# A change to a kernel

A Trainium2 kernel in raw Bass. Each change is traced through the code before it is run; then its result is given, and at the end why.

## The inputs

From the reference program:

~~~python
D_MODEL = 1024
BATCH = 1
SEQ = 256
DEPTH = 1
N_BRANCH = 4
BRANCH_W = D_MODEL // 2
DN_HEADS = 4
DN_DK = BRANCH_W // DN_HEADS
DN_DV = BRANCH_W // DN_HEADS
DN_CHUNK = 64
CONV_W = 4
GM_GROUPS = 4
GM_CH = BRANCH_W // GM_GROUPS
GM_CHUNK = 128
SW_HEADS = 8
SW_KV_HEADS = 2
SW_HD = BRANCH_W // SW_HEADS
SW_WINDOW = 128
SW_BLOCK = 128
MEM_LEN = 256
XM_HEADS = 4
XM_HD = BRANCH_W // XM_HEADS
EPS = 1e-6
NEG_INF = -1e30
IN_SPLITS = [
    3 * BRANCH_W,
    BRANCH_W,
    DN_HEADS,
    DN_HEADS,
    2 * BRANCH_W,
    BRANCH_W,
    SW_HEADS * SW_HD,
    SW_KV_HEADS * SW_HD,
    SW_KV_HEADS * SW_HD,
    BRANCH_W,
    XM_HEADS * XM_HD,
    BRANCH_W,
    N_BRANCH * D_MODEL,
]
D_IN = sum(IN_SPLITS)
DEPTH_2 = 2
N_MIXERS = 2
RMS_EPS = 1e-6
FFN_HIDDEN = 2816
Q_BLOCK = 128
NEG = -1e30
MLA_HEADS = 16
MLA_Q_LORA = 384
MLA_KV_LORA = 256
MLA_NOPE = 64
MLA_ROPE = 32
MLA_V = 64
ROPE_THETA = 10000.0
NSA_HEADS = 16
NSA_GROUPS = 4
NSA_QK = 64
NSA_V = 64
def setup_inputs(seed=0):
    out = dict(first_inputs(seed))
    for name, value in second_inputs(seed + 1).items():
        if name != "x":
            out[name + "_2"] = value
    return out
def setup_inputs(seed=0):
    import zlib
    import numpy as np
    out = dict(_drawn_inputs(seed))
    spreads = {}
    factors = {'norm_mem': 5.956,
     'sinks': 6.086,
     'ffn_norm_a_2': 8.0,
     'mix_norm_2': 8.0,
     'ffn_norm_b_2': 8.0,
     'final_norm_2': 32.648,
     'mla_q_norm_2': 8.0,
     'mla_kv_norm_2': 8.0,
     'nsa_cmp_pos_k_2': 22.44,
     'nsa_cmp_pos_v_2': 30.912,
     'rel_bias_2': 4.884}
    for name, (base, spread) in spreads.items():
        noise = np.random.default_rng([zlib.crc32(name.encode()), seed]).standard_normal(out[name].shape)
        drawn = base * np.exp(spread * noise) if base else spread * noise
        out[name] = __import__('jax').numpy.asarray(drawn.astype(out[name].dtype))
    for name, factor in factors.items():
        out[name] = (out[name] * factor).astype(out[name].dtype)
    return out
~~~

## The kernel

This version passes the check below. Parts that the changes do not touch are left out, as marked.

~~~python
import numpy as np
from contextlib import ExitStack
import concourse.bass as bass
from concourse import mybir
F32 = mybir.dt.float32
F32R = mybir.dt.float32r
ALU = mybir.AluOpType
ACT = mybir.ActivationFunctionType
AX = mybir.AxisListType
P = 128
S = 256
TT = S // P
D = 1024
KC = D // P
TW = 2048
CW = TW // KC
SLOTS = 3
EPS = 1e-6
NEG = -1e30
FFN = 2816
FT = FFN // CW
BW = 512
NBR = 4
DN_H = 4
SW_H, SW_KV, SW_D, SW_WIN = 8, 2, 64, 128
XM_H = 4
MLA_H, MLA_QL, MLA_KVL, MLA_N, MLA_R, MLA_V = 16, 384, 256, 64, 32, 64
NSA_H, NSA_G, NSA_D = 16, 4, 64
NSA_R = NSA_H // NSA_G
CMP_L, CMP_ST = 32, 16
NCMP = (S - CMP_L) // CMP_ST + 1
BUCKETS = 32
PAIRS = TT * DN_H
BRANCH = [3, 1, 2, 0]
FIRST = [[f"gate{BRANCH[0]}{half}{g}" for g in range(2)] for half in range(2)]
FIRST_UP = [f"up{BRANCH[0]}{half}" for half in range(2)]
def plan():
    t = ["mk0", "mk1", "mv0", "mv1"]
    t += ["xmq0", "xmq1", "xmz0", "xmz1"]
    t += ["swq0", "swq1", "swkv", "swz0", "swz1"]
    t += ["gmv0", "gmv1", "gmu0", "gmu1", "gmz0", "gmz1"]
    t += ["ba"] + [f"dn{j}" for j in range(6)]
    t += [FIRST[0][0], FIRST[0][1], FIRST_UP[0], FIRST[1][0], FIRST[1][1], "dnz0", "dnz1", FIRST_UP[1]]
    for n in BRANCH[1:]:
        for half in range(2):
            t += [f"gate{n}{half}0", f"gate{n}{half}1", f"up{n}{half}"]
    t += [f"out{j}" for j in range(4)]
    t += ffn_names(0)
    t += ["mlain0", "mlain1", "mlain2"] + [f"uq{j}" for j in range(4)] + ["uk", "uv"]
    t += [f"mlao{j}" for j in range(4)]
    t += ffn_names(1) + ffn_names(2)
    t += ["nkc", "nvc", "nq0", "ng", "nq1", "nq2", "nq3", "nks", "nvs", "nkw", "nvw"]
    t += [f"nsao{j}" for j in range(4)]
    t += ffn_names(3)
    return t + ["pad"]
def ffn_names(f):
    t = [f"f{f}g0", f"f{f}u0"]
    for i in range(1, FT):
        t += [f"f{f}g{i}", f"f{f}u{i}", f"f{f}d{i - 1}"]
    return t + [f"f{f}d{FT - 1}"]
PLAN = plan()
USED = {"ba": KC * P, "ng": KC * P, "uq0": 1536, "uq1": 1536, "uq2": 1536, "uq3": 1536}
TILE = {n: i for i, n in enumerate(PLAN)}
NT = len(PLAN)
PLAIN = [n for n in PLAN if n[0] not in "fu" and n[:4] != "gate" and n != "pad"]
UNIT = {n: i for i, n in enumerate(PLAIN)}
VEC = {}
_at = 0
for _n, _w in (("pre", 8), ("mem", 8), ("fa0", 8), ("fa1", 8), ("mx0", 8), ("mx1", 8), ("fb0", 8),
               ("fb1", 8), ("qn", 3), ("kvn", 2), ("conv", 48)):
    VEC[_n] = _at
    _at += _w
# ... lines 73 to 87 stand in the diff
def constants():
    j = np.arange(P)[:, None]
    i = np.arange(P)[None, :]
    con = np.zeros((P, NCON), np.float32)
    def put(name, a):
        con[:, CON[name]:CON[name] + a.shape[1]] = a
    put("ident", (i == j) * 1.0)
    put("upto", (j <= i) * 1.0)
    put("before", (j < i) * 1.0)
    put("ones", np.ones((P, P)))
    dist = P + j - np.arange(2 * P)[None, :]
    put("causal", np.where(dist >= 0, 0.0, NEG))
    put("window", np.where((dist >= 0) & (dist < SW_WIN), 0.0, NEG))
    put("rowok", (j + P * np.arange(TT)[None, :] >= CMP_L - 1) * 1.0)
    half = MLA_R // 2
    inv = np.float32(10000.0) ** (-np.arange(half, dtype=np.float32) * np.float32(2.0) / MLA_R)
    ang = np.arange(S, dtype=np.float32)[None, :] * inv[:, None].astype(np.float32)
    rope = np.zeros((P, S), np.float32)
    rope[64:96] = np.tile(np.cos(ang), (2, 1))
    rope[96:112], rope[112:128] = -np.sin(ang), np.sin(ang)
    put("rope", rope)
    level = np.zeros((P, LEVELS, P), np.float32)
    for n in range(LEVELS):
        s = 1 << n
        level[:, n] = (j // (2 * s) == i // (2 * s)) & (i % (2 * s) >= s) & (j % (2 * s) < s)
    dist = np.arange(2 * S) - S
    n = np.maximum(dist, 0)
    exact = BUCKETS // 2
    large = exact + (np.log(np.maximum(n, 1).astype(np.float32) / exact) / np.float32(np.log(128 / exact))
                     * (BUCKETS - exact)).astype(np.int32)
    bucket = np.where(n < exact, n, np.minimum(large, BUCKETS - 1))
    hot = np.zeros((BUCKETS + 1, 2 * S), np.float32)
    hot[bucket, np.arange(2 * S)] = 1.0
    hot[BUCKETS] = dist < 0
    return con, level.reshape(P, LEVELS * P), hot
def lay_out(a):
    def cols(w, c0, n=CW):
        k = w.shape[0] // P
        return w[:, c0:c0 + n].reshape(k, P, n).transpose(1, 0, 2).reshape(P, k * n)
    def narrow(w, c0, n):
        return cols(np.concatenate([w[:, c0:c0 + n], np.zeros((D, P - n), np.float32)], axis=1), 0, P)
    w_in = a["w_in"][0]
    mkv = a["w_mem_kv"][0]
    win_m, wuq, wukv = a["mla_w_in_2"][0], a["mla_w_uq_2"][0], a["mla_w_ukv_2"][0]
    win_n = a["nsa_w_in_2"][0]
    o_qkv, o_z, o_b = 0, 1536, 2048
    o_uv = o_b + 2 * DN_H
    o_gz = o_uv + 1024
    o_sq = o_gz + 512
    o_sk = o_sq + 512
    o_sz = o_sk + 256
    o_xq = o_sz + 512
    o_xz = o_xq + 512
    o_g = o_xz + 512
    stream = np.zeros((NT, P, TW), np.float32)
    def put(name, t):
        stream[TILE[name], :, :t.shape[1]] = t
    for j in range(2):
        rows = slice(512 * j, 512 * j + 512)
        put(f"mk{j}", cols(mkv, CW * j))
        put(f"mv{j}", cols(mkv[rows], BW, 512))
        for name, o in (("xmq", o_xq), ("swq", o_sq), ("gmu", o_uv), ("gmz", o_gz)):
            put(f"{name}{j}", cols(w_in, o + CW * j))
        for name, o in (("xmz", o_xz), ("swz", o_sz), ("gmv", o_uv + BW), ("dnz", o_z)):
# ... lines 152 to 154 left out
    for j in range(6):
        put(f"dn{j}", cols(w_in, o_qkv + CW * j))
    for n in range(NBR):
# ... lines 158 to 169 left out
            put(f"f{f}g{i}", cols(g, CW * i))
            put(f"f{f}u{i}", cols(u, CW * i))
            put(f"f{f}d{i}", cols(d[CW * i:CW * (i + 1)], 0, D))
    put("mlain0", cols(win_m, 0))
    put("mlain1", cols(win_m, CW))
    rope = win_m[:, 640:672]
    last = np.concatenate([win_m[:, 512:640], np.zeros((D, 64), np.float32), rope, rope[:, 16:],
                           rope[:, :16]], axis=1)
    put("mlain2", cols(last, 0))
    q = wuq.reshape(MLA_QL, MLA_H, MLA_N + MLA_R)
    q = np.concatenate([q, q[:, :, 80:96], q[:, :, 64:80]], axis=2).reshape(MLA_QL, MLA_H * P)
    for j in range(4):
        put(f"uq{j}", cols(q, 512 * j, 512))
    kv = wukv.reshape(MLA_KVL, MLA_H, 2, 64)
    put("uk", cols(np.ascontiguousarray(kv[:, :, 0]).reshape(MLA_KVL, D), 0, D))
    put("uv", cols(np.ascontiguousarray(kv[:, :, 1]).reshape(MLA_KVL, D), 0, D))
    for n, name in enumerate(("nkc", "nvc", "nks", "nvs", "nkw", "nvw")):
        put(name, cols(win_n, D + CW * n))
    put("ng", narrow(win_n, 2560, 3 * NSA_H))
    vec = np.zeros((P, NVEC), np.float32)
    for name, v in (("pre", a["norm_pre"][0]), ("mem", a["norm_mem"][0]), ("fa0", a["ffn_norm_a_2"][0]),
                    ("fa1", a["ffn_norm_a_2"][1]), ("mx0", a["mix_norm_2"][0]), ("mx1", a["mix_norm_2"][1]),
                    ("fb0", a["ffn_norm_b_2"][0]), ("fb1", a["ffn_norm_b_2"][1]),
                    ("qn", a["mla_q_norm_2"][0]), ("kvn", a["mla_kv_norm_2"][0]),
                    ("conv", a["conv_w"][0])):
        v = v.reshape(-1, P).T
        vec[:, VEC[name]:VEC[name] + v.shape[1]] = v
    row = np.zeros((P, NROW), np.float32)
    for name, v in (("onorm", a["dn_norm"][0]), ("gmn", a["gm_norm"][0]), ("bs", a["spatial_b"][0].reshape(-1)),
                    ("dtb", np.tile(a["dt_bias"][0], TT)), ("alog", np.tile(a["a_log"][0], TT)),
                    ("sink", a["sinks"][0])):
        row[:, ROW[name]:ROW[name] + v.shape[0]] = v[None, :]
    con, level, hot = constants()
    con[:, CON["gains"]:CON["gains"] + NVEC] = vec
    tok = lambda v: v[0].reshape(TT, P, D).transpose(1, 0, 2)
    blk = lambda w: w[0].reshape(CMP_L // 2, P, P).transpose(1, 0, 2).reshape(P, TW)
    pos = lambda p: p[0].reshape(CMP_L // 2, P).T
    tbl = np.full((BUCKETS + 1, NSA_H), NEG, np.float32)
    tbl[:BUCKETS] = a["rel_bias_2"]
    arrays = {
        "stream": stream, "x": tok(a["x"]), "mem": tok(a["mem"]), "row": row, "con": con,
        "level": level, "hot": hot,
        "spatial": a["spatial_w"][0].transpose(1, 0, 2), "bucket_bias": tbl,
        "post": np.broadcast_to(a["norm_post"][0], (P, D)),
        "final": np.broadcast_to(a["final_norm_2"], (P, D)),
        "w1": np.stack([blk(a["nsa_cmp_w1_k_2"]), blk(a["nsa_cmp_w1_v_2"])], axis=1),
        "w2": np.stack([a["nsa_cmp_w2_k_2"][0], a["nsa_cmp_w2_v_2"][0]], axis=1),
        "pos": np.stack([pos(a["nsa_cmp_pos_k_2"]), pos(a["nsa_cmp_pos_v_2"])], axis=1),
    }
    return {k: np.ascontiguousarray(v, dtype=np.float32) for k, v in arrays.items()}
def build(nc, A, out):
    ctx = ExitStack()
    with ctx:
        def sb(name, shape, dt=F32):
            return ctx.enter_context(nc.sbuf_tensor(name, shape, dt))
        def sem(name):
            return ctx.enter_context(nc.semaphore(name))
        raw = [sb(f"raw{i}", [P, TW]) for i in range(SLOTS)]
        high = [sb(f"high{i}", [P, TW], F32R) for i in range(SLOTS)]
        low = [sb(f"low{i}", [P, TW], F32R) for i in range(SLOTS)]
        x = sb("x", [P, TT, D])
        xs = sb("xs", [P, TT, D])
        nt = sb("nt", [P, 2, KC, S], F32R)
        nth, ntl = nt[:, 0], nt[:, 1]
# ... lines 234 to 248 stand in the diff
        ps = [ctx.enter_context(nc.psum_tensor(f"ps{i}", [P, 512], F32)) for i in range(4)]
        gate_ps = ctx.enter_context(nc.psum_tensor("ps4", [P, 1024], F32))
        up_ps = ctx.enter_context(nc.psum_tensor("ps6", [P, 1024], F32))
        ps += [b[:, 512 * i:512 * i + 512] for b in (gate_ps, up_ps) for i in range(2)]
        line = nc.dram_tensor("bias_by_distance", (NSA_H, 2 * S), F32).ap()
        def carve(memory, sizes, base=0):
            got, at = {}, base
            for name, size in sizes:
                got[name] = memory[:, at:at + size]
                at += size
            assert at <= memory.shape[1], (at, sizes)
            return got
        def c_(name, w):
            return con[:, CON[name]:CON[name] + w]
        ident, upto, before, ones = (c_(n, P) for n in ("ident", "upto", "before", "ones"))
        causal, window = c_("causal", 256), c_("window", 256)
        used_small = [0]
        def tiny(w):
            used_small[0] += w
            assert used_small[0] <= 1000
            return small[:, used_small[0] - w:used_small[0]]
        def r3(ap, a):
            return ap.rearrange("p (a b) -> p a b", a=a)
        def vcol(name, c):
            return vec[:, VEC[name] + c:VEC[name] + c + 1]
        def rowof(name, w):
            return row[:, ROW[name]:ROW[name] + w]
        at_buf = carve(scr, [("s", 1024), ("p", 1024)])
        at_s = [at_buf["s"][:, 0:512], at_buf["s"][:, 512:1024], xs[:, 0, 0:512]]
        at_p = [at_buf["p"][:, 512 * i:512 * i + 512] for i in range(2)]
# ... lines 279 to 285 stand in the diff
        ml = carve(scr, [("buf", 2048), ("q", 4096), ("k", 4096), ("v", 2048), ("y", 2048)])
        mlc = carve(late, [("rot", 512), ("kr", 512)], 1280)
        mls = carve(late, [("kv", 512), ("kvn", 512), ("diag", 512)], 4352)
        mlb = carve(scr, [("sq", 1280), ("rows", 512)])
        ch_ = yth.rearrange("p n k s -> p (n k) s")[:, 4:9]
        cl_ = ytl.rearrange("p n k s -> p (n k) s")[:, 0:5]
        ns = carve(scr, [("buf", 2048), ("q", 2048), ("ks", 2048), ("vs", 512), ("vw", 512), ("xk", 1280),
                         ("xv", 1280), ("bias", 4096)])
        ns_xk_at = 2048 + 2048 + 2048 + 512 + 512
        ns["kw"] = scr[:, ns_xk_at:ns_xk_at + 2048]
        nl = carve(late, [("w1", 4096), ("y", 2048), ("vc", 1024)])
        nt_ = carve(late, [("hot", 512), ("tbl", 16), ("line", 512)], 4096)
        sems = {}
        def s_(name):
            if name not in sems:
                sems[name] = ctx.enter_context(nc.semaphore(name))
            return sems[name]
        raw_here = [s_(f"raw_here{i}") for i in range(SLOTS)]
        w_high, w_low, w_used = s_("w_high"), s_("w_low"), s_("w_used")
        bank_done = [s_("bank_done0"), s_("bank_done1")]
        def val(base, i):
            return base if i is None else i[0] * i[1] + base
        def by(i, step):
            return None if i is None else (i, step)
        def split_high(act, t, i=None):
            act.wait_ge(raw_here[t % SLOTS], val(16 * (t // SLOTS + 1), by(i, 16)))
            if t >= SLOTS:
                act.wait_ge(w_used, val(t - SLOTS + 1, by(i, SLOTS)))
            n = TW if i is not None else USED.get(PLAN[t], TW)
            nc.scalar.activation(high[t % SLOTS][:, 0:n], raw[t % SLOTS][:, 0:n], ACT.Copy).then_inc(w_high, 1)
        def split_low(dve, t, i=None):
            dve.wait_ge(w_high, val(t + 1, by(i, SLOTS)))
            n = TW if i is not None else USED.get(PLAN[t], TW)
            nc.vector.tensor_tensor(low[t % SLOTS][:, 0:n], raw[t % SLOTS][:, 0:n],
                                    high[t % SLOTS][:, 0:n].bitcast(F32), ALU.subtract).then_inc(w_low, 1)
        def plain_free(name):
            return UNIT[name] // 2
        def bank_of(name):
            return 4 + UNIT[name] % 2
        class Chain:
            def __init__(self, eng, name):
                self.eng, self.sem, self.n = eng, s_(name), 0
            def mark(self, ins):
                ins.then_inc(self.sem, 1)
                self.n += 1
            def link(self, ins):
                self.mark(ins)
                self.eng.wait_ge(self.sem, self.n)
            def join(self):
                self.eng.wait_ge(self.sem, self.n)
        as3 = lambda ap, n: ap.rearrange("p (t c) -> p t c", t=n)
        NTM, NTY = (nt_m[:, 0], nt_m[:, 1]), (nt_y[:, 0], nt_y[:, 1])
        TURNS = {
            "mem": (xs, 8, "mem") + NTM, "pre": (xs, 8, "pre", nth, ntl),
            "ym": (as3(xm["y"], TT), 4, None, yth[:, 0], ytl[:, 0]),
            "yc": (as3(sw["y"], TT), 4, None, yth[:, 2], ytl[:, 2]),
            "ya": (as3(dn["kt"], TT), 4, None, yth[:, 3], ytl[:, 3]),
            "mly": (as3(ml["y"], TT), 8, None) + NTY,
            "nsy": (as3(nl["y"], TT), 8, None) + NTY,
        }
        turn_at, n_ = {}, 0
        for name, spec in TURNS.items():
            turn_at[name] = n_
            n_ += (spec[1] + 1) // 2
# ... lines 350 to 355 left out
        def pe_turn(pe, name, waits={}):
            src = TURNS[name][0]
            for b, count, chunks in turn_banks(name):
                if b in waits:
                    pe.wait_ge(*waits[b])
                for c in chunks:
                    for t in range(TT):
                        at = 256 * (c - 2 * b) + P * t
                        last = nc.tensor.transpose(turn_bank(name, b)[:, at:at + P], src[:, t, P * c:P * c + P], ident)
# ... lines 365 to 408 left out
        norm_src = {"mem": scr[:, 0:TT * D].rearrange("p (t c) -> p t c", t=TT)}
# ... lines 410 to 460 left out
        def pe_norm(pe, name):
            n = SCALED.index(name)
            for t in range(TT):
                pe.wait_ge(norm_scaled, TT * n + t + 1)
                for b, _, chunks in turn_banks(name):
                    for c in chunks:
                        at = 256 * (c - 2 * b) + P * t
                        last = nc.tensor.transpose(ps[b][:, at:at + P], xs[:, t, P * c:P * c + P], ident)
# ... lines 469 to 473 left out
        diag = scr[:, SCR - 512:SCR - 256].rearrange("p (t c) -> p t c", t=TT)
        root_row = scr[:, SCR - 256:SCR]
# ... lines 476 to 482 left out
        def pe_late_turn(pe, name, t, chunks, part):
            pe.wait_ge(x_ready, updated(NORM_OF[name], part))
            for c in chunks:
                ins = nc.tensor.transpose(late_bank(name, c)[:, P * t:P * t + P], x[:, t, P * c:P * c + P], ident)
# ... lines 487 to 501 left out
        def pool_late_root(pool, ch, name):
# ... lines 503 to 509 left out
            for t in range(TT):
                nc.gpsimd.tensor_scalar(diag[:, t, :], ident, norm_rs[name][:, t:t + 1], 1.0, ALU.mult, ALU.mult)\
# ... lines 512 to 514 left out
        def pe_late_root(pe, name):
# ... lines 516 to 519 left out
            for t in range(TT):
                last = nc.tensor.matmul(root_bank(name)[:, P * t:P * t + P], ones, diag[:, t, :], start=True, stop=True)
# ... lines 522 to 564 left out
        def pe_plain(pe, name, kind, after=None, acts=NT_):
# ... lines 566 to 646 left out
        for h in range(XM_H):
            UNITS.append(dict(q=xm["q"][:, S * h:S * h + S], k=xm["k"][:, S * h:S * h + S],
                              v=[r3(xm["v"], TT)[:, t, P * h:P * h + P] for t in range(TT)],
                              d=P, causal=False, mask=None, scale=P ** -0.5))
        for h in range(SW_H):
            kv = h // (SW_H // SW_KV)
            UNITS.append(dict(q=sw["q"][:, S * (h // 2):S * (h // 2) + S], k=padded(sw["k"], kv, h % 2),
                              v=[r3(sw["v"], TT)[:, t, 64 * kv:64 * kv + 64] for t in range(TT)],
                              d=64, causal=True, mask=window, scale=SW_D ** -0.5))
        for h in range(MLA_H):
            UNITS.append(dict(q=r3(ml["q"], MLA_H)[0:96, h, :], k=r3(ml["k"], MLA_H)[0:96, h, :],
                              v=[r3(ml["v"], TT)[:, t, 64 * h:64 * h + 64] for t in range(TT)],
                              d=64, causal=True, mask=causal, scale=None))
        for kk, vv in (("ks", "vs"), ("kw", "vw")):
            for h in range(NSA_H):
                g = h // NSA_R
                UNITS.append(dict(q=ns["q"][:, S * (h // 2):S * (h // 2) + S], k=padded(ns[kk], g, h % 2),
                                  v=[r3(ns[vv], TT)[:, t, 64 * g:64 * g + 64] for t in range(TT)],
                                  d=64, causal=True, mask=r3(ns["bias"], NSA_H)[:, h, ::-1], scale=NSA_D ** -0.5))
# ... lines 666 to 675 left out
        def cols_of(u, t):
            return slice(0, 256) if t == 1 else slice(256, 384 if u["causal"] else 512)
# ... lines 678 to 683 left out
        def pe_y(pe, name, c):
# ... lines 685 to 687 left out
            for t in range(TT):
                at = 256 * (c % 2) + P * t
                last = nc.tensor.transpose(y_bank(name, b)[:, at:at + P], src[:, t, P * c:P * c + P], ident)
# ... lines 691 to 723 left out
        def pe_units(pe, first, n, lead, ready, fill=None, y=None):
            def scores(a):
                u = UNITS[a]
                if a >= 2:
                    pe.wait_ge(at_max if u["causal"] and UNITS[a - 2]["causal"] else at_exp, a - 1)
# ... lines 729 to 733 left out
            def turn_probs(a):
# ... lines 735 to 738 left out
                for c in range(0, cols_of(u, 0).stop, P):
                    last = nc.tensor.transpose(ps[2 + a % 2][:, c:c + P], at_s[a % 3][:, c:c + P], ident)
# ... lines 741 to 755 left out
            for a in range(first, first + n + 3):
# ... lines 757 to 760 left out
                if fill and a == first + n + 1:
                    fill(0)
                if first <= a - 2 < first + n:
                    turn_probs(a - 2)
                if fill and a == first + n + 2:
                    fill(1)
# ... lines 767 to 784 left out
        def act_units(act, first, n, lead, sinks=False, y=None, splits=()):
            for a in range(first, first + n + 2):
# ... lines 787 to 790 left out
                if a < first + n:
# ... lines 792 to 797 left out
                    src = at_s[b] if u["causal"] else ps[a % 2]
                    if sinks:
                        nc.scalar.activation(at_sinkexp[r], at_nm[r], ACT.Exp,
                                             bias=row[:, ROW["sink"] + a - first:ROW["sink"] + a - first + 1])
# ... lines 802 to 814 left out
        def dve_units(dve, ch, first, n, evac, lead, sinks=False, y=None, weigh=None, splits=()):
            for a in range(first, first + n + 4):
# ... lines 817 to 826 left out
                if a < first + n:
# ... lines 828 to 831 left out
                    if u["causal"]:
                        for t in (1, 0):
                            c = cols_of(u, t)
                            m = u["mask"] if t == 1 else u["mask"][:, P:2 * P]
                            ch.mark(nc.vector.tensor_tensor_reduce(at_s[b][:, c], ps[a % 2][:, c], m, 1.0, -3e38,
                                                                   ALU.add, ALU.max, at_mx[r][:, t:t + 1]))
                    else:
                        for t in (1, 0):
                            ch.mark(nc.vector.tensor_reduce(at_mx[r][:, t:t + 1], ps[a % 2][:, cols_of(u, t)],
                                                            AX.X, ALU.max))
                if e >= first and sinks:
                    dve.wait_ge(ch.sem, small_done)
                    ch.mark(nc.vector.reciprocal(at_inv[re], at_sum[re]))
                elif e >= first and weigh:
                    dve.wait_ge(ch.sem, small_done)
                    ch.mark(weigh(e, at_inv[re]))
                ch.join()
                if e >= first:
                    dve.wait_ge(at_out, e + 1)
                    evac(e, ps[6 + e % 2], at_inv[re]).then_inc(at_read, 1)
                if a < first + n:
                    if sinks:
                        ins = nc.vector.tensor_scalar(at_nm[r], at_mx[r], -u["scale"],
                                                      neg_sink[:, a - first:a - first + 1], ALU.mult, ALU.min)
                    elif u["scale"] is None:
                        ins = nc.vector.tensor_tensor(at_nm[r], at_mx[r], q_negscale, ALU.mult)
                    else:
                        ins = nc.vector.tensor_scalar(at_nm[r], at_mx[r], -u["scale"], None, ALU.mult)
                    ins.then_inc(at_max, 1)
                b, off = divmod(a - (first + n - 2 * KC) - 10, 4)
                if y and off == 0 and b >= 0:
                    dve_y(dve, y, b)
            for name in splits:
                dve_step(dve, name)
            if y:
                dve_y(dve, y, 3)
        def bc(ap, n):
            return ap.unsqueeze(2).broadcast_to([ap.shape[0], ap.shape[1], n])
        def rep(ap, n):
            return ap.unsqueeze(1).broadcast_to([ap.shape[0], n, ap.shape[1]])
        zeroed, mixer_root = s_("zeroed"), s_("mixer_root")
        ZEROED = ["sw_k", "conv", "ks", "xk", "xv", "vc", "cmp", "kw"]
        MIXERS = ["gm", "dn_in", "dn_out"]
        def zeroed_here(eng, name):
            eng.wait_ge(zeroed, ZEROED.index(name) + 1)
        def mixer_root_here(eng, name):
            eng.wait_ge(mixer_root, MIXERS.index(name) + 1)
        out_written = s_("out_written")
        first_here = [s_(f"first_here{b}") for b in range(3)]
        first_high, first_low = s_("first_high"), s_("first_low")
        mem_here, ident_here, x_here, row_here = [s_("mem_here0"), s_("mem_here1")], s_("ident_here"), s_("x_here"), \
            s_("row_here")
        def act_step(act, name):
            if TILE[name] + 2 < NT:
                split_high(act, TILE[name] + 2)
        def dve_step(dve, name):
            if TILE[name] + 2 < NT:
                split_low(dve, TILE[name] + 2)
        sw_turned, sw_v = s_("sw_turned"), s_("sw_v")
        sw_vt = xm["q"][:, 0:S]
        gm_loaded, gm_sum, gm_vn, gm_wturned, gm_wmask, gm_mixed, gm_y, gm_high, gm_low = (
            s_("gm_" + n) for n in ("loaded", "sum", "vn", "wturned", "wmask", "mixed", "y",
                                    "high", "low"))
        gm_ss, gm_ms, gm_rs = tiny(TT), tiny(TT), tiny(TT)
        d_ba = tiny(16)
        d_beta, d_z, d_az, d_l, d_sp, d_ea, d_g, d_egc, d_dm, d_ekd = (tiny(PAIRS) for _ in range(10))
        d_gc = tiny(16)
        d_ss, d_ms, d_rs = tiny(16), tiny(16), tiny(16)
# ... lines 900 to 906 stand in the diff
        d_E, d_Es, d_Lm = (dn["cact"][:, 1024 * n:1024 * n + 1024] for n in range(3))
        d_L, d_A = dn["kb"], dn["qt"]
        d_Lms = [d_Lm, d_Es]
        d_u, d_wt, d_S, d_vn = (dn["cact"][:, a:b] for a, b in ((0, 1024), (1024, 1536), (1536, 2048),
                                                              (2048, 2560)))
        d_qg = dn["cin"][:, 2048:2560]
        d_kbt = xs[:, 0, :]
        d_level = xs[:, 1, 0:LEVELS * P].rearrange("p (l i) -> p l i", l=LEVELS)
        d_sz = late[:, 6144:7168]
        heads = lambda ap: ap.rearrange("p (t h d) -> p t h d", t=TT, h=DN_H)
        pair = lambda ap, n: ap[:, P * n:P * n + P]
        (dn_conv, dn_act, dn_turn, dn_tok, dn_sum, dn_ready, dn_fm, dn_fa, dn_fd, dn_absz,
         dn_exps, dn_g, dn_gcs, dn_gcd, dn_egs, dn_diff, dn_ed, dn_kk, dn_la, dn_lm, dn_p, dn_pc, dn_y,
         dn_t, dn_u, dn_uc, dn_wc, dn_o0, dn_sc, dn_ws, dn_vnd, dn_o1, dn_osum, dn_out,
         dn_level, dn_tap0, dn_bas) = (
            s_("dn_" + n) for n in ("conv", "act", "turn", "tok", "sum", "ready", "fm", "fa", "fd",
                                    "absz", "exps", "g", "gcs", "gcd", "egs", "diff", "ed", "kk", "la",
                                    "lm", "p", "pc", "y", "t", "u", "uc", "wc", "o0", "sc", "ws", "vnd", "o1",
                                    "osum", "out", "level", "tap0", "bas"))
        kn_ = lambda t: [tok[:, t, 4 + h, :] for h in range(DN_H)]
        qn_ = lambda t: [tok[:, t, h, :] for h in range(DN_H)]
        DN_TURNS = [
            (kn_(0), dn["kt"][:, 0:512], 0), (kn_(1), dn["kt"][:, 512:1024], 1),
            (qn_(0), dn["qt"][:, 0:512], 2), (qn_(1), dn["qt"][:, 512:1024], 3),
            ([pair(dn["kb"], h) for h in range(4)], d_kbt[:, 0:512], 6),
            ([pair(dn["kb"], 4 + h) for h in range(4)], d_kbt[:, 512:1024], 7),
            ([pair(d_qg, h) for h in range(4)], dn["qgt"], 0),
        ]
        def attention_evac(y, first, d, z=None):
            def evac(a, o, inv):
                h = a - first
                for t in range(TT):
                    c = slice(d * h, d * h + d)
                    if z is None:
                        last = nc.vector.tensor_scalar(y[:, t, c], o[:, d * t:d * t + d], inv[:, t:t + 1], None,
                                                       ALU.mult)
                    else:
                        last = nc.vector.scalar_tensor_tensor(out=y[:, t, c], in0=o[:, d * t:d * t + d],
                                                              scalar=inv[:, t:t + 1], in1=z[:, t, c],
                                                              op0=ALU.mult, op1=ALU.mult)
                return last
            return evac
        ff_gcross, ff_ucross, ff_gsum, ff_usum, ff_gnorm, ff_gate, ff_h, ff_hhigh, ff_hlow, ff_quarter = (
            s_("ff_" + n) for n in ("gcross", "ucross", "gsum", "usum", "gnorm", "gate", "h", "hhigh", "hlow",
                                    "quarter"))
        def halves(banks):
            b = banks.rearrange("p (j half s) -> p j half s", j=2, half=2)
            return b[:, :, 0, :], b[:, :, 1, :]
        hth_last, htl_last = nth[:, KC - 2:KC, :], ntl[:, KC - 2:KC, :]
        QUARTERS = [(tt, half) for half in range(2) for tt in range(TT)]
        def quarters(follow):
            return QUARTERS if follow else [(tt, half) for tt in range(TT) for half in range(2)]
        def pe_ffn(pe, f, follow=None):
            tb = TILE[f"f{f}g0"]
            n0 = FT * f
            name = f"f{f}"
            def first_gate():
                weights_here(pe, tb)
                if f:
                    pe.wait_ge(ff_gsum, n0)
                w = slot(tb, KC, CW)
                before_ = {"f0": ("out2", "out3"), "f1": ("mlao2", "mlao3"), "f3": ("nsao2", "nsao3")}.get(name)
                j0 = bank_of(before_[0]) - 4 if before_ else 0
                ready = 4
# ... lines 971 to 1201 left out
        mg_sig, mg_mul, mg_add, mg_high, mg_low, mg_post = (
            s_("mg_" + n) for n in ("sig", "mul", "add", "high", "low", "post"))
# ... lines 1204 to 1206 left out
        def act_merged(act, n):
            a, b = MERGED[n]
            act.wait_ge(mg_add, 4 * (NBR - 1) - 2 + n)
# ... lines 1210 to 1232 left out
        def pe_merge_up(pe, n, half, i=None):
# ... lines 1234 to 1238 left out
            ys = (yth[:, n, :, :], ytl[:, n, :, :]) if i is None else \
                tuple(y[:, bass.ds(i + n, 1), :, :].rearrange("p o k s -> p (o k) s") for y in (yth, ytl))
# ... lines 1241 to 1243 left out
        first = [late[:, 2048:3072], dn["tok"][:, 0:1024]]
# ... lines 1245 to 1250 left out
        def pe_first_up(pe, half, b):
            t = TILE[FIRST_UP[half]]
            weights_here(pe, t)
            for c in (2 * b, 2 * b + 1):
                last = by_feature(ps[6 + b][:, S * (c % 2):S * (c % 2) + S], slot(t, 4, 512), P * c,
                                  (yth[:, 0], ytl[:, 0]), 4)
# ... lines 1257 to 1323 left out
        rope_ = c_("rope", S)
# ... lines 1325 to 1335 left out
        w2s = sb("w2s", [P, 2, 64])
        poss = sb("poss", [P, 2, CMP_L // 2])
# ... lines 1338 to 1354 left out
        final_gain = scr[:, 4096:4096 + D]
        def finished(q):
            return scr[:, 6144 + 512 * q:6656 + 512 * q]
# ... lines 1358 to 1361 left out
        def _(sp):
            sp.dma_start(norm_src["mem"][:, 0, :], A["mem"][:, 0, :]).then_inc(mem_here[0], 16)
            sp.dma_start(con[:, 0:CON["upto"]], A["con"][:, 0:CON["upto"]]).then_inc(ident_here, 16)
# ... lines 1365 to 1371 left out
            sp.dma_start(con[:, CON["upto"]:NCON], A["con"][:, CON["upto"]:NCON]).then_inc(row_here, 16)
# ... lines 1373 to 1387 left out
        def _(pool):
# ... lines 1389 to 1402 left out
            nc.gpsimd.memset(cin[:, :, 0:3], 0.0).then_inc(zeroed, 1)
# ... lines 1404 to 1420 left out
            for n, root in enumerate([norm_rs["mx0"][:, t:t + 1] for t in range(TT)]
                                     + [m_rs[:, TT + t:TT + t + 1] for t in range(TT)]):
                nc.gpsimd.tensor_scalar(m_diag[:, n, :], ident, root, 1.0, ALU.mult, ALU.mult).then_inc(ml_diag, 1)
# ... lines 1424 to 1457 left out
        def _(act):
# ... lines 1459 to 1540 left out
            nc.scalar.activation(yth[:, 1], r3(gm["sq"], 4), ACT.Copy).then_inc(gm_high, 1)
# ... lines 1542 to 1545 left out
            for j in range(6):
                name = f"dn{j}"
                act_step(act, name)
                if j == 3:
                    act.wait_ge(dn_absz, 1)
                    nc.scalar.activation(r3(d_beta, TT), r3(d_ba, TT)[:, :, 0:DN_H], ACT.Sigmoid).then_inc(dn_exps, 1)
                    nc.scalar.activation(d_ea, rowof("alog", PAIRS), ACT.Exp).then_inc(dn_exps, 1)
                    ch.link(nc.scalar.activation(d_l, d_az, ACT.Exp, scale=-1.0))
                    nc.scalar.activation(d_l, d_l, ACT.Ln, bias=one_col).then_inc(dn_exps, 1)
                bank_read(name, nc.scalar.activation(cin[:, 2 * j:2 * j + 2, 3:3 + S], r3(read_bank(act, name), 2),
                                                     ACT.Copy))
                wait_bank(act, name)
                for c in (2 * j, 2 * j + 1):
                    last = nc.scalar.activation(cact[:, c, :], cin[:, c, 0:S], ACT.Copy, scale=vcol("conv", c))
                last.then_inc(dn_tap0, 1)
                if j:
                    act.wait_ge(dn_conv, j)
                    nc.scalar.activation(cact[:, 2 * j - 2:2 * j, :], cact[:, 2 * j - 2:2 * j, :], ACT.Silu)\
                        .then_inc(dn_act, 1)
            act.wait_ge(dn_conv, 6)
            nc.scalar.activation(cact[:, 10:12, :], cact[:, 10:12, :], ACT.Silu).then_inc(dn_act, 1)
# ... lines 1567 to 1569 left out
            for c in range(2 * DN_H):
                last = nc.scalar.activation(dn["cin"][:, 1024 + P * c:1024 + P * c + P], tok[:, 1, c, :], ACT.Square,
# ... lines 1572 to 1609 left out
            with act.Fori(0, NBR - 3) as i:
# ... lines 1611 to 1726 left out
        def _(dve):
# ... lines 1728 to 1749 left out
            ch.mark(nc.vector.tensor_scalar(neg_sink, rowof("sink", SW_H), -1.0, None, ALU.mult))
# ... lines 1751 to 1777 left out
            for t in range(TT):
                c = slice(512 * t, 512 * t + 512)
                nc.vector.scalar_tensor_tensor(out=gm["v"][:, c], in0=gm["v"][:, c], scalar=gm_rs[:, t:t + 1],
                                               in1=rowof("gmn", 512), op0=ALU.mult, op1=ALU.mult)\
# ... lines 1782 to 1785 left out
            for g in range(4):
                last = nc.vector.tensor_tensor(pair(gm["wt"], g), pair(ps[0], g), upto, ALU.mult)
# ... lines 1788 to 1793 left out
            bs = r3(rowof("bs", 512), 4)
            for b in range(2):
                for t in range(TT):
                    src = ps[1 + b].rearrange("p (g t c) -> p g t c", g=2, t=TT)[:, :, t, :]
                    dst = gm["sq"].rearrange("p (g t c) -> p g t c", g=4, t=TT)[:, 2 * b:2 * b + 2, t, :]
                    ch.mark(nc.vector.tensor_tensor(dst, src, bs[:, 2 * b:2 * b + 2, :], ALU.add))
# ... lines 1800 to 1802 left out
            nc.vector.tensor_tensor(ytl[:, 1], r3(gm["sq"], 4), yth[:, 1].bitcast(F32), ALU.subtract)\
# ... lines 1804 to 1806 left out
            for j in range(6):
                name = f"dn{j}"
                dve_step(dve, name)
                dve.wait_ge(dn_tap0, j + 1)
                if j == 1:
                    dve.wait_ge(dn_bas, 1)
                    ch.link(nc.vector.tensor_copy(d_ba, ps[3][:, 0:16]))
                    ch.link(nc.vector.tensor_tensor(r3(d_z, TT), r3(d_ba, TT)[:, :, DN_H:2 * DN_H],
                                                    r3(rowof("dtb", PAIRS), TT), ALU.add))
# ... lines 1816 to 1823 left out
                for tap in range(1, 4):
                    for c in (2 * j, 2 * j + 1):
                        w = vcol("conv", 12 * tap + c)
                        ins = nc.vector.scalar_tensor_tensor(out=cact[:, c, :], in0=cin[:, c, tap:tap + S],
                                                             scalar=w, in1=cact[:, c, :], op0=ALU.mult,
# ... lines 1829 to 1835 left out
            for j in range(6):
                dve.wait_ge(dn_turn, j + 1)
                nc.vector.tensor_copy(tok[:, :, 2 * j:2 * j + 2, :],
# ... lines 1839 to 1841 left out
            sqb = dn["cin"][:, 0:2048].rearrange("p (t c d) -> p t c d", t=TT, c=2 * DN_H)
            ch.link(nc.vector.tensor_tensor(sqb[:, 0], tok[:, 0, 0:8, :], tok[:, 0, 0:8, :], ALU.mult))
# ... lines 1844 to 1848 left out
            for n in range(PAIRS):
                nc.vector.scalar_tensor_tensor(out=pair(d_E, n), in0=pair(ps[1 + n // 4], n % 4),
                                               scalar=d_gc[:, n:n + 1], in1=upto, op0=ALU.subtract, op1=ALU.mult)\
# ... lines 1852 to 1856 left out
            for t in range(TT):
                ch.mark(nc.vector.tensor_tensor(tok[:, t, 0:8, :], tok[:, t, 0:8, :], bc(d_rs[:, 8 * t:8 * t + 8], P),
                                                ALU.mult))
            for t in range(TT):
                ch.mark(nc.vector.tensor_tensor(tok[:, t, 8:12, :], tok[:, t, 8:12, :],
                                                bc(d_beta[:, 4 * t:4 * t + 4], P), ALU.mult))
            ch.join()
            kb = heads(dn["kb"])
            for t in range(TT):
                ch.mark(nc.vector.tensor_tensor(kb[:, t], tok[:, t, 4:8, :], bc(d_beta[:, 4 * t:4 * t + 4], P),
# ... lines 1867 to 1869 left out
            nc.vector.tensor_tensor(r3(dn["rw"], 4), kb[:, 1], bc(d_egc[:, 4:8], P), ALU.mult)
            nc.vector.tensor_tensor(r3(dn["kd"], 4), tok[:, 0, 4:8, :], bc(d_ekd[:, 0:4], P), ALU.mult)
            nc.vector.tensor_tensor(r3(d_qg, 4), tok[:, 1, 0:4, :], bc(d_egc[:, 4:8], P), ALU.mult)\
# ... lines 1873 to 1900 left out
            ch.mark(nc.vector.tensor_tensor(r3(d_TT, PAIRS), rep(ident, PAIRS), r3(d_Lms[0], PAIRS), ALU.subtract))
# ... lines 1902 to 1905 left out
            for b in range(2):
                dve.wait_ge(dn_p, b + 1)
                nc.vector.tensor_tensor(r3(d_T[:, 512 * b:512 * b + 512], 4), rep(ident, 4), r3(ps[b][:, :], 4),
                                        ALU.subtract).then_inc(dn_t, 1)
            for l in range(1, LEVELS):
# ... lines 1911 to 1919 left out
                if l == 2:
                    dve.wait_ge(dn_la, 2)
                    nc.vector.tensor_tensor(r3(d_A, PAIRS), r3(d_A, PAIRS), rep(upto, PAIRS), ALU.mult).then_inc(dn_la, 1)
# ... lines 1923 to 1933 left out
            o = dn["kt"]
# ... lines 1935 to 1944 left out
            ch.link(nc.vector.tensor_tensor(r3(o, PAIRS), r3(o, PAIRS), rep(rowof("onorm", P), PAIRS), ALU.mult))
# ... lines 1946 to 1951 left out
            with dve.Fori(0, NBR - 3) as i:
# ... lines 1953 to 2121 left out
            for t in range(TT):
# ... lines 2123 to 2127 left out
                ok = con[:, CON["rowok"] + t:CON["rowok"] + t + 1]
# ... lines 2129 to 2175 left out
        def _(pe):
            pe.wait_ge(ident_here, 16)
            for t in range(TT):
                pe.wait_ge(mem_here[t], 16)
                for b, _, chunks in turn_banks("mem"):
                    for c in chunks:
                        at = 256 * (c - 2 * b) + P * t
                        last = nc.tensor.transpose(ps[b][:, at:at + P], norm_src["mem"][:, t, P * c:P * c + P], ident)
# ... lines 2184 to 2226 left out
            for t in range(TT):
                last = nc.tensor.transpose(ps[2][:, P * t:P * t + P], sw_vt[:, P * t:P * t + P], ident)
# ... lines 2229 to 2242 left out
            for g in range(4):
                last = nc.tensor.transpose(pair(ps[0], g), pair(gm["w"], g), ident)
# ... lines 2245 to 2255 left out
            for j in range(6):
                pe_plain(pe, f"dn{j}", "F")
                if j == 0:
                    wait_bank(pe, "ba")
                    for t in range(TT):
                        last = nc.tensor.transpose(ps[3][:, 8 * t:8 * t + 8], d_bat[:, P * t:P * t + P],
                                                   ident[0:2 * DN_H, 0:2 * DN_H])
# ... lines 2263 to 2266 left out
            for j in range(6):
# ... lines 2268 to 2270 left out
                for t in range(TT):
                    for c in range(2):
                        at = 256 * t + P * c
                        last = nc.tensor.transpose(ps[j % 4][:, at:at + P], cact[:, 2 * j + c, P * t:P * t + P], ident)
# ... lines 2275 to 2279 left out
            nc.tensor.matmul(ps[0][:, 0:8], upto, d_g, start=True, stop=True)
            nc.tensor.matmul(ps[0][:, 8:16], ones, d_g, start=True, stop=True)
            for n in range(PAIRS):
                last = nc.tensor.matmul(pair(ps[1 + n // 4], n % 4), pair(d_Lm, n), upto, start=True, stop=True)
# ... lines 2284 to 2289 left out
            for n, (src, _, b) in enumerate(DN_TURNS):
# ... lines 2291 to 2296 left out
                for h in range(DN_H):
                    last = nc.tensor.transpose(pair(ps[b], h), src[h], ident)
                last.then_inc(dn_fm, 1)
            for rhs, first_pair, bank, from_act, from_dve in ((dn["qt"], 0, 3, 2, 2), (d_kbt, 0, 1, 3, 2),
                                                              (d_kbt, 4, 2, 3, 3), (dn["qt"], 4, 6, 3, 3)):
                pe.wait_ge(dn_fa, from_act)
                pe.wait_ge(dn_fd, from_dve)
                for n in range(first_pair, first_pair + 4):
                    last = nc.tensor.matmul(pair(ps[bank], n % 4), pair(dn["kt"], n), pair(rhs, n),
# ... lines 2306 to 2311 left out
            for l in range(LEVELS):
# ... lines 2313 to 2320 left out
                for b in range(2):
# ... lines 2322 to 2324 left out
                    for n in range(4 * b, 4 * b + 4):
                        last = nc.tensor.matmul(pair(ps[b], n % 4), pair(d_Lms[l % 2], n),
                                                pair(d_T, n) if l else ident, start=True, stop=True)
# ... lines 2328 to 2342 left out
            for n in range(PAIRS):
                last = nc.tensor.matmul(pair(ps[n // 4], n % 4), pair(d_TT, n), tok[:, n // 4, 8 + n % 4, :],
                                        start=True, stop=True)
            last.then_inc(dn_u, 1)
            for h in range(DN_H):
                last = nc.tensor.matmul(pair(ps[2], h), pair(dn["rw"], h), pair(d_TT, 4 + h), start=True, stop=True)
# ... lines 2349 to 2355 left out
            for h in range(DN_H):
                last = nc.tensor.matmul(pair(ps[6], h), pair(dn["kd"], h), pair(d_u, h), start=True, stop=True)
# ... lines 2358 to 2366 left out
            for h in range(DN_H):
                nc.tensor.matmul(pair(ps[0], h), pair(dn["qgt"], h), pair(d_S, h), start=True, stop=False,
# ... lines 2369 to 2382 left out
            with pe.Fori(0, NBR - 3) as i:
# ... lines 2384 to 2389 left out
            pe.wait_ge(mg_sig, 4 * NBR)
# ... lines 2391 to 2399 left out
            pe.wait_ge(mg_mul, 4 * NBR)
# ... lines 2401 to 2414 left out
            for j in range(4):
                t = TILE[f"uq{j}"]
                weights_here(pe, t)
                for b in range(2):
# ... lines 2419 to 2425 left out
                    if j + b == 0:
                        pe.wait_ge(ml_chigh, 3)
                        for n, chunks in enumerate((range(3), range(3, 5))):
                            for tt in range(TT):
                                for c in chunks:
                                    at = TT * n + tt
                                    last = nc.tensor.matmul(ps[6][:, at:at + 1], m_sq[:, c, P * tt:P * tt + P],
                                                            ones[:, 0:1], start=c == chunks[0], stop=c == chunks[-1])
                        last.then_inc(ml_sum, 1)
                if j == 1:
                    pe.wait_ge(ml_diag, 4)
                    for n in range(4):
                        last = nc.tensor.matmul(pair(ps[7], n), ones, m_diag[:, n, :], start=True, stop=True)
# ... lines 2439 to 2480 left out
            for t in range(TT):
                last = nc.tensor.transpose(ps[6][:, 48 * t:48 * t + 48], n_gt[:, P * t:P * t + P],
                                           ident[0:48, 0:48])
# ... lines 2484 to 2527 left out
            for t in range(TT):
# ... lines 2529 to 2531 left out
                for g in range(NSA_G):
                    last = nc.tensor.transpose(pair(ps[t], g), xs[:, 0, 512 * t + P * g:512 * t + P * g + P], ident)
# ... lines 2534 to 2565 left out
~~~

## The check

Each version is built for the chip and then run in the instruction-level simulator with its race detector on. The run must end, and the outputs must be finite and agree with the reference within bounds. A version can fail by a data race, a semaphore race, a deadlock, NaN or inf, wrong values, a read of memory that it has not written, or a refusal by the build. The simulator fills memory that was never written with NaN and refuses most reads of bytes that still belong to an earlier tile. The race detector takes semaphore waits and drains, with what follows from them, as order. Queue order serves between TensorE's matmuls and transposes, except in the row-tile case below; on another engine it does not order a compute instruction's write after an earlier compute instruction's read, whatever the distance. It also counts as data races, when nothing orders them, two engines on one PSUM bank and 32-partition quadrant, reads included; two matmuls from different row tiles of one tiling mode into one bank and quadrant; and two Pool instructions in which different Q7 cores both read or both write the same 16 partitions, the cores being counted from each operand's start partition. A wait on an engine's compute instruction covers its earlier compute instructions. Most reads of SBUF or PSUM bytes last written under another tensor's name are refused, padding included.

## Change 1, to the kernel above

~~~diff
--- before.py
+++ after.py
@@ -73,15 +73,15 @@
 NVEC = _at
 ROW = {}
 _at = 0
-for _n, _w in (("onorm", 128), ("gmn", 512), ("bs", 512), ("dtb", 8), ("alog", 8), ("sink", 8)):
+for _n, _w in (("onorm", 128), ("gmn", 512), ("bs", 512), ("dtb", 8), ("alog", 8), ("sink", 8), ("fill", 8)):
     ROW[_n] = _at
     _at += _w
 NROW = _at
 LEVELS = 7
 CON = {}
 _at = 0
-for _n, _w in (("ident", 128), ("gains", NVEC), ("upto", 128), ("before", 128), ("ones", 128), ("causal", 256),
-               ("window", 256), ("rowok", 2), ("rope", 256)):
+for _n, _w in (("ident", 128), ("gains", 128), ("upto", 128), ("before", 128), ("ones", 128), ("causal", 256),
+               ("window", 256), ("rope", 256), ("rowok", 32)):
     CON[_n] = _at
     _at += _w
 NCON = _at
@@ -234,15 +234,17 @@
         row = sb("row", [P, NROW])
         con = sb("con", [P, NCON])
         vec = con[:, CON["gains"]:CON["gains"] + NVEC]
-        small = sb("small", [P, 1000])
+        small = sb("small", [P, 1024])
         SCR = 14336
         with nc.sbuf_tensor("scr_a", [P, 2048], F32), nc.sbuf_tensor("nt_y", [P, 2, KC, S], F32R) as nt_y, \
                 nc.sbuf_tensor("scr_b", [P, 3072], F32), nc.sbuf_tensor("nt_m", [P, 2, KC, S], F32R) as nt_m:
             pass
         scr = sb("scr", [P, SCR])
+        half_line = sb("half_line", [P, 8])
         with nc.sbuf_tensor("yth", [P, NBR, 4, S], F32R) as yth, \
                 nc.sbuf_tensor("ytl", [P, NBR, 4, S], F32R) as ytl:
             pass
+        rest_of_line = sb("rest_of_line", [P, 8])
         hth = sb("hth", [P, 2, S], F32R)
         htl = sb("htl", [P, 2, S], F32R)
         late = sb("late", [P, 7168])
@@ -279,7 +281,7 @@
         xm = carve(scr, [("k", 1024), ("v", 1024), ("q", 1024), ("z", 1024), ("y", 1024)], 2048)
         sw = carve(scr, [("q", 1024), ("k", 1024), ("v", 256), ("z", 1024), ("y", 1024)], 7168)
         gm = carve(scr, [("u", 1024), ("z", 1024), ("v", 1024), ("w", 512), ("wt", 512), ("sq", 1024)], 2048)
-        dn = carve(scr, [("cin", 3108), ("cact", 3072), ("tok", 3072), ("kb", 1024), ("rw", 512),
+        dn = carve(scr, [("cin", 3120), ("cact", 3072), ("tok", 3072), ("kb", 1024), ("rw", 512),
                          ("kt", 1024), ("qt", 1024), ("qgt", 512), ("kd", 512)])
         mg = carve(scr, [("sg", 2048), ("prod", 2048), ("m", 2048), ("o", 2048), ("post", 1024)])
         ff = carve(scr, [("sg", 512), ("h", 512), ("g", 512), ("u", 512)])
@@ -900,7 +902,7 @@
         d_os, d_om, d_or = tiny(PAIRS), tiny(PAIRS), tiny(PAIRS)
         d_bat = dn["kb"][0:2 * DN_H, 0:S]
         n_gt = scr[0:3 * NSA_H, 0:S]
-        cin = dn["cin"].rearrange("p (c t) -> p c t", c=12)
+        cin = dn["cin"][:, 0:3108].rearrange("p (c t) -> p c t", c=12)
         cact = dn["cact"].rearrange("p (c t) -> p c t", c=12)
         tok = dn["tok"].rearrange("p (t c d) -> p t c d", t=TT, c=12)
         d_T, d_TT, d_P = (dn["cin"][:, 1024 * n:1024 * n + 1024] for n in range(3))
~~~

### Trace

1. The hunks, in order.
 - `ROW` gains `("fill", 8)`; `NROW` goes from 1168 to 1176.
 - `CON`: `gains` goes from `NVEC` to 128 columns, `rope` moves ahead of `rowok`, and `rowok` goes from 2 to 32.
 - `small` goes from 1000 to 1024 columns.
 - `half_line` [P, 8] is allocated after `scr`, before the scoped `yth` and `ytl`. `rest_of_line` [P, 8] is allocated after that scope ends, before `hth`, `htl` and `late`.
 - `dn["cin"]` is carved at 3120 instead of 3108.
 - The `cin` view is cut to `[:, 0:3108]`.

2. `ROW`: does any offset move? `fill` is last, so `onorm` to `sink` stay. `lay_out` builds `row = np.zeros((P, NROW))`, so the 8 new columns arrive as zeros. Closed.

3. `CON`: `NVEC` is 64 (eight entries of 8) + 3 + 2 + 48 = 117, and 117 fits in 128. `vec` still takes `NVEC` columns, and the host writes `con[:, CON["gains"]:CON["gains"] + NVEC]`. The two loads split at `CON["upto"]`, now 256, and together cover 0 to `NCON`, the 11 padding columns included. `rowok` is read at `CON["rowok"] + t`, t = 0 and 1, and `put` writes `a.shape[1]` = 2 columns there. `rope` is found by name. Closed.

4. `small`: `tiny` still asserts at most 1000, so columns 1000 to 1023 are never handed out. Closed.

5. Space, in bytes per partition, over the printed allocations:
 - raw/high/low: 9 * 8192 = 73728
 - x and xs: 16384
 - nt: 16384
 - row: 4704
 - con: 1440 * 4 = 5760
 - small: 4096
 - scr: 57344
 - half_line and rest_of_line: 64
 - hth and htl: 4096
 - late: 28672
 - w2s and poss: 640

 The sum is 211872. The Trainium skill's SBUF page leaves about 208 KiB = 212992 after the descriptor scratch. There are about 1,000 bytes to spare. Growth over the old version is about 356 bytes. Any allocation in omitted lines cannot be counted, so the printed ones fit.

6. `dn` carve: 3120 + 3072 + 3072 + 1024 + 512 + 1024 + 1024 + 512 + 512 = 13872, under 14336, so the assert holds. `cin` as `(c t)` with c = 12 needs 3108 = 12 * 259, and the cut view gives exactly that. `d_T, d_TT, d_P` use 0 to 3072 and `d_qg` uses 2048 to 2560; both fit. `cact` now starts at 3120, and its slices are relative. `kd` ends at 13872, past `diag`'s start at 13824, but it ended at 13860 before, so that overlap existed already. Does a new neighbour get touched? Most of what follows `cin` moves by 12 columns inside a region that the xm, sw and gm carves already overlap. The waits that separate those phases are mostly in omitted lines. No printed line shows a boundary crossed.

7. The scoped allocation. Let B be the address, in floats, where `yth` starts. `yth` is NBR * 4 * S = 4096 floats, so it takes B to B+4096, and `ytl` takes B+4096 to B+8192. On leaving the `with` both are released, and the next allocations reuse the space from B.
 - Before: `hth` at B, `htl` at B+512, `late` at B+1024 to B+8192. The areas coincide exactly.
 - After: `rest_of_line` at B, `hth` at B+8, `htl` at B+520, `late` at B+1032 to B+8200.

 `half_line` moves B itself, and so moves both sides alike. It does not compensate for `rest_of_line`, which moves `late`, `hth` and `htl` but not `yth` and `ytl`. Any rounding of the 32 bytes upward makes the relative shift larger, not zero.

8. Which slices of `late` are used while `yth` or `ytl` is live? `first = [late[:, 2048:3072], dn["tok"][:, 0:1024]]` holds the first branch's gate halves, and `d_sz = late[:, 6144:7168]` holds the DeltaNet z.
 - `d_sz` before: B+7168 to B+8192, exactly `ytl[:, 3]`.
 - `d_sz` after: B+7176 to B+8200, the tail of `ytl[:, 3]` plus 8 floats beyond `ytl`.

 `ytl[:, 3]` belongs to `"ya"`, which is formed from `dn["kt"]` at the end of that mixer. No other branch's slice is entered. This place closes.

9. `first[0]` before: B+1024+2048 = B+3072 to B+4096, exactly `yth[:, 3]`, also `"ya"`'s and not yet written. After: B+3080 to B+4104. The last 8 floats lie at B+4096 to B+4104, which is `ytl[:, 0, 0, 0:8]`. Is that slice live? `TURNS["ym"]` is `(..., yth[:, 0], ytl[:, 0])`, the memory attention output's high and low parts. It is formed from `xm["y"]`, whose region the gm and dn phases then reuse.

10. Who reads it afterwards? `pe_first_up` multiplies `slot(t, 4, 512)` by `(yth[:, 0], ytl[:, 0])` over all 4 k-chunks. Every call therefore reads `ytl[:, 0, 0, 0:8]` as a moving operand. The plan orders `FIRST[0][0], FIRST[0][1], FIRST_UP[0], FIRST[1][0], FIRST[1][1], dnz0, dnz1, FIRST_UP[1]`. One gate tile gives 256 features, that is 2 * 256 floats per partition, so half 0 fills the 1024 floats of `first[0]`. The last 8 are features' chunk 3, tokens 248 to 255, from `FIRST[0][1]`.

11. Could the write be later than every read? `FIRST_UP[1]` is five tiles after `FIRST[0][1]`. The plain tiles between them alternate over banks 4 and 5, and the weight slots repeat every 3 tiles. The gate is the multiplier of the up result, so it is stored before that branch completes. The writing lines are left out, so the engine and the exact wait between the gate write and `FIRST_UP[0]` are unseen. If `FIRST_UP[0]` is not ordered after it, those reads also form a race between that engine and TensorE. `FIRST_UP[1]` comes far enough behind that the bytes then carry the name `late`.

12. What does such a read meet? The bytes at B+4096 to B+4104 were last written as `late` and are read as `ytl`. The check refuses this as a read of another tensor's bytes. Were it allowed, gate values would stand in place of tiny low parts and the first 8 tokens would go wrong.

13. Remaining places: `hth` and `htl` serve the FFNs, and the other `late` carves belong to MLA and NSA, after the merge has consumed the branch outputs in `yth` and `ytl`; MLA reuses these as `ch_` and `cl_`, which end before `mlc` and `mls` start. No earlier printed conflict appears there.

14. Ranking. The misaligned overlay of `late` over `ytl[:, 0]` is met on every schedule, at the first branch's up product. The forecast is a refused read of `ytl` bytes last written as `late`. A data race at `FIRST_UP[0]` is the close alternative, since the deciding waits are unseen. Wrong values would follow only if neither were reported. The padding of `row`, `con`, `small` and `cin` is harmless as far as printed.

Verdict before the run: it reads memory that it has not written, or goes out of bounds (chance of passing: 4 in 100).

### Result

The version failed with a data race.

~~~text
RaceCondition: Single-core race (core 0)
READ(ytl) without proper synchronization with prior op WRITE(late) which is Activation instruction #161, but this READ is only synchronized with Activation instructions through #152.
Prior Instruction I-618 : ACT Activation wait:S[w_used]>=28 out=[dt.float32@late_set+2560:[[7168, 128], [1, 512]]] in=[dt.float32@ps4_set+512:[[1024, 128], [1, 512]], 0, 1, 0] func=ActivationFunctionType.Sigmoid  update:S[mg_sig]++1
Current Instruction I-5489 :  PE Matmult out=[dt.float32@ps6_set:[[1024, 128], [1, 256]]] in=[dt.float32r@ytl_set:[[4096, 128], [1, 256]], dt.float32r@high1_set:[[2048, 128], [1, 128]]] start_tensor_calc=False stop_tensor_calc=False tile_size=(128, 128) tile_position=(0, 0) 
~~~

## Trying a fix

Steps 9 and 11 hold. Activation #161 writes `late` 2560 to 3071, the second half of `first[0]`; I-5489 reads `ytl` chunk 0 with `high1`, slot 28 % 3, so `FIRST_UP[0]`. It is ordered only through #152. `late` must again start 1024 floats past `yth`.

~~~diff
--- before.py
+++ after.py
@@ -245,8 +245,8 @@
                 nc.sbuf_tensor("ytl", [P, NBR, 4, S], F32R) as ytl:
             pass
-        rest_of_line = sb("rest_of_line", [P, 8])
         hth = sb("hth", [P, 2, S], F32R)
         htl = sb("htl", [P, 2, S], F32R)
         late = sb("late", [P, 7168])
+        rest_of_line = sb("rest_of_line", [P, 8])
         ps = [ctx.enter_context(nc.psum_tensor(f"ps{i}", [P, 512], F32)) for i in range(4)]
         gate_ps = ctx.enter_context(nc.psum_tensor("ps4", [P, 1024], F32))
~~~

With `rest_of_line` behind `late`, `first[0]` covers exactly `yth[:, 3]` and `d_sz` exactly `ytl[:, 3]`, as in the passing version. Tensors after the pad keep their new places and the space total is unchanged. No wait moves. The remaining risk is the 12-float shift inside `dn`, whose pieces still appear to meet the same neighbours, and left-out lines. Chance of passing: 93 in 100.

The patched version passed the check.

The run confirms the restored alignment and finds nothing behind it; no chip ran the patched version. The patch cures the fault: the gate half no longer enters `ytl`, and no order is added. Both pads stay; `hth`, `htl` and `late` only start 8 floats earlier than the change had them. "Steps 9 and 11 hold" is too wide: step 11's "five tiles" is six. The other hunks passed only together.

## Why change 1 failed

When one engine reads bytes that another writes, semaphore waits or drains must order the two. The message reports that TensorE's read was ordered only through Activation #152, and the write is #161. What protected these lines before the change was placement: the gate half ended at B+4096, inside `yth[:, 3]`, then idle.

A chip would be harmed (not run): by the code's addresses, sigmoid values replace low parts that `FIRST_UP[1]` also reads, and the Trainium skill ("Trainium Architecture — The Big Picture") says engines synchronize only through semaphores.

The trace in hindsight. Steps 7 to 10 found the overlap. Step 11 left the wait "unseen" and step 14 ranked the refused read first. The printed code already pointed to a race. `pe_first_up` begins with `weights_here(pe, t)` and shows no gate wait. `act_step` splits tile `TILE[name] + 2`, so tile 28's weights are likely split in the step of tile 26, ahead of tile 27's sigmoid; the calls are left out. The weight handshake then does not cover that write.

Step 12's refusal needs the write ordered first; the unordered pair was met earlier.

Three counts were wrong. In step 11 `FIRST_UP[1]` is tile 33, six after tile 27, not five. In step 1 the widths 128 + 512 + 512 + 8 + 8 + 8 give 1176 before the change, so `NROW` goes from 1176 to 1184. In step 5 `row` is then 4736 bytes, the total 211904 and the spare about 900; the conclusion stands.

To carry over. When padding is inserted among allocations that deliberately reuse a released scope, recompute both sides' offsets. For any new overlap, check whether the reader's semaphore waits reach the writer's instruction before predicting a stale-name read; where weights are split two tiles ahead, a wait for them need not cover the previous tile's evacuation.
